# A change to a kernel

A Trainium2 kernel in raw Bass. Each change is traced through the code before it is run; then its result is given, and at the end why.

## The inputs

From the reference program:

~~~python
D_MODEL = 1024
BATCH = 1
SEQ = 1024
DEPTH = 1
DEC_BATCH = 8
DEC_SEQ = 8
PAST_LEN = 1024
PAGE_SIZE = 128
D_RNN = D_MODEL
N_RNN_BLOCKS = 8
RNN_BLOCK = D_RNN // N_RNN_BLOCKS
CONV_W = 4
RG_C = 8.0
N_HEADS = 8
HEAD_DIM = 64
KV_DIM = 2 * HEAD_DIM
D_ATTN = N_HEADS * KV_DIM
D_FF = 3 * D_MODEL
FFN_CONV_W = 3
N_BUCKETS = 32
MAX_DISTANCE = 128
Q_BLOCK = 128
EPS = 1e-6
D_IN = D_RNN + 3 * D_ATTN + 2 * D_MODEL
kernel_name = 'hawk_diffattn_gated_merge_convffn_step'
~~~

The reference program's inputs, by name, type and shape:

~~~text
x_prompt: float32 [1, 1024, 1024]
x_sample: float32 [8, 8, 1024]
cache_k: float32 [1, 80, 128, 8, 128]
cache_v: float32 [1, 80, 128, 8, 128]
page_table: int32 [8, 8]
state_rglru_h: float32 [1, 8, 1024]
state_rglru_conv: float32 [1, 8, 3, 1024]
state_ffn_conv: float32 [1, 8, 2, 6144]
w_in: float32 [1, 1024, 6144]
conv_w: float32 [1, 4, 1024]
conv_b: float32 [1, 1024]
rg_w_a: float32 [1, 8, 128, 128]
rg_b_a: float32 [1, 1024]
rg_w_x: float32 [1, 8, 128, 128]
rg_b_x: float32 [1, 1024]
rg_a_param: float32 [1, 1024]
lambda_q1: float32 [1, 64]
lambda_k1: float32 [1, 64]
lambda_q2: float32 [1, 64]
lambda_k2: float32 [1, 64]
subln_g: float32 [1, 128]
rel_bias: float32 [32, 8]
w_out: float32 [1, 1024, 1024]
norm_attn: float32 [1, 1024]
norm_ffn: float32 [1, 1024]
w_up: float32 [1, 1024, 6144]
ffn_conv_w: float32 [1, 3, 6144]
ffn_conv_b: float32 [1, 6144]
w_down: float32 [1, 3072, 1024]
norm_final: float32 [1024]
~~~

## The kernel

This version passes the check below. Parts that the changes do not touch are left out, as marked.

~~~python
import math
from contextlib import ExitStack, contextmanager
import numpy as np
import concourse.bass as bass
from concourse import mybir
F32 = mybir.dt.float32
F32R = mybir.dt.float32r
I32 = mybir.dt.int32
ALU = mybir.AluOpType
ACT = mybir.ActivationFunctionType
D = 1024
SEQ = 1024
DEC_B, DEC_T = 8, 8
NS = DEC_B * DEC_T
NTOK = SEQ + NS
PAST, PAGE = 1024, 128
NPAGES = PAST // PAGE
H, HD = 8, 64
# ... lines 19 to 21 left out
FCONV_W = 3
N_BUCKETS, MAX_DIST = 32, 128
EPS = 1e-6
RG_C = 8.0
LAMBDA_INIT = 0.8 - 0.6 * math.exp(-0.3 * 0)
KT = D // 128
NT = 9
# ... lines 29 to 31 left out
U0 = PAST + DEC_T - 1
UW = 432
NU = 3 * UW
BW = SEQ + 128
NKEYS = PAST + DEC_T
ROW = {}
# ... lines 38 to 42 left out
NROW = _at
FROW = FCONV_W + 1 + DEC_B * (FCONV_W - 1)
# ... lines 45 to 63 left out
    return bass.AP(tensor=ap.tensor, offset=ap.offset, ap=[[0, parts], [1, n]])
def front(nc, sb, sem, ins, c):
# ... lines 66 to 83 left out
    sp_t = sb("sp_t", [128, 6, KT], F32)
    ps = c.ps
    x_in = [sem(f"n1_x_in{t}") for t in range(NT)]
    g_in = sem("n1_g_in")
    eps_set = sem("n1_eps_set")
    ssq_done = sem("n1_ssq_done")
    std_done = sem("n1_std_done")
    inv_done = sem("n1_inv_done")
    xn_done = sem("n1_xn_done")
    xt_done = sem("n1_t_done")
    hi_done = sem("n1_hi_done")
    lo_done = sem("n1_lo_done")
    frow_in = sem("frow_in")
    fprm_t = sem("fprm_t")
    fprm_sb = sem("fprm_sb")
    fprm_out = sem("fprm_out")
    prm_in = sem("prm_in")
    tab_in = sem("tab_in")
    lam_in = sem("lam_in")
    sub_in = sem("sub_in")
    id_zero = sem("id_zero")
    id_done = sem("id_done")
    fills = sem("fills")
    prm_t = sem("prm_t")
    rows_mm = sem("rows_mm")
    rows_sb = sem("rows_sb")
    rows_out = sem("rows_out")
    chain = sem("setup_chain")
    s_lsum = sem("s_lsum")
    s_lexp = sem("s_lexp")
    s_nl = sem("s_nl")
    s_nlb = sem("s_nlb")
    s_abs = sem("s_abs")
    s_e = sem("s_e")
    s_w = sem("s_w")
    s_ln = sem("s_ln")
    a_view = c.prm[:, :, ROW["rg_a_param"][0]]
    xp, xsm = flat(ins["x_prompt"]), flat(ins["x_sample"])
    def rows(t):
        return NS if t == NT - 1 else 128
    with nc.Block() as block:
        @block.sync
        def _(sp):
            def load_x(t):
                src = xsm[:, :] if t == NT - 1 else xp[128 * t:128 * (t + 1), :]
                sp.dma_start(xt[0:rows(t), t, :], src).then_inc(x_in[t], 16)
            load_x(0)
            for i, name in enumerate(("lambda_q1", "lambda_k1", "lambda_q2", "lambda_k2")):
                sp.dma_start(lam[:, i, :], ins[name]).then_inc(lam_in, 16)
            sp.dma_start(g[:, :], broadcast_row(ins["norm_attn"], 128)).then_inc(g_in, 16)
            load_x(1)
            load_x(2)
            for name in ("conv_w", "conv_b", "rg_b_a", "rg_b_x", "rg_a_param"):
                r, n = ROW[name]
                sp.dma_start(prow[r:r + n, :], flat(ins[name])).then_inc(prm_in, 16)
            r, n = ROW["h0"]
            sp.dma_start(prow[r:r + n, :], flat(ins["state_rglru_h"])).then_inc(prm_in, 16)
            r, n = ROW["conv_state"]
            sp.dma_start(prow[r:r + n, :], flat(ins["state_rglru_conv"])).then_inc(prm_in, 16)
            load_x(3)
            sp.dma_start(oh[:, :], ins["bucket_onehot"]).then_inc(tab_in, 16)
            sp.dma_start(rel[0:N_BUCKETS, :], ins["rel_bias"]).then_inc(tab_in, 16)
# ... lines 146 to 160 stand in the diff
        @block.gpsimd
        def _(pool):
            pool.memset(c.ident[:, :], 0.0).then_inc(id_zero, 1)
# ... lines 164 to 169 stand in the diff
                n, u = rows(t), t % 2
                pe.wait_ge(xn_done, t + 1)
                for q in range(2):
                    if t >= 2:
                        pe.wait_ge(lo_done, 2 * (t - 2) + q + 1)
                    for k in range(4):
                        last = pe.transpose(ps[:, 2 * u + q, 128 * k:128 * k + n],
                                            xn[0:n, u, 512 * q + 128 * k:512 * q + 128 * (k + 1)],
                                            c.ident[0:n, 0:n])
                    last.then_inc(xt_done, 1)
            pe.wait_ge(id_done, 1)
            tile(0)
            tile(1)
            pe.wait_ge(prm_in, 16 * 7)
            for k in range(KT):
                last = pe.transpose(ps[:, 4, NROW * k:NROW * (k + 1)], prow[:, 128 * k:128 * (k + 1)],
                                    c.ident[0:NROW, 0:NROW])
            last.then_inc(prm_t, 1)
            tile(2)
            pe.wait_ge(tab_in, 32)
            pe.wait_ge(fills, 3)
            for i in range(3):
                last = pe.matmul(ps[0:H, 5 + i, 0:UW], rel[:, :], oh[:, UW * i:UW * (i + 1)],
                                 start=True, stop=True)
            last.then_inc(rows_mm, 1)
            tile(3)
            pe.wait_ge(s_nl, 1)
# ... lines 197 to 202 stand in the diff
            for k in range(2 * half):
# ... lines 204 to 211 stand in the diff
            act.wait_ge(s_lsum, 1)
            act.activation(lexp[:, :], lsum[:, :], ACT.Exp).then_inc(s_lexp, 1)
            act.wait_ge(eps_set, 1)
            def ssq(t):
                n = rows(t)
                act.wait_ge(x_in[t], 16)
                act.activation(junk[0:n, :], xt[0:n, t, :], ACT.Square,
                               accum_out=st[0:n, t, 0:1]).then_inc(ssq_done, 1)
                act.wait_ge(ssq_done, t + 1)
                act.activation(st[0:n, t, 1:2], st[0:n, t, 0:1], ACT.Sqrt, bias=eps[0:n, :],
                               scale=1.0 / D).then_inc(std_done, 1)
            def high(t):
                n, u = rows(t), t % 2
                for q in range(2):
                    act.wait_ge(xt_done, 2 * t + q + 1)
                    act.activation(c.h_hi[:, 4 * q:4 * q + 4, 128 * t:128 * t + n],
                                   ps[:, 2 * u + q, :].rearrange("p (k n) -> p k n", k=4)[:, :, 0:n],
                                   ACT.Copy).then_inc(hi_done, 1)
            ssq(0)
            ssq(1)
            for t in range(NT):
# ... lines 233 to 253 stand in the diff
            def link(ins_):
                n_[0] += 1
                ins_.then_inc(chain, 1)
                dve.wait_ge(chain, n_[0])
            dve.memset(eps[:, :], EPS).then_inc(eps_set, 1)
            dve.memset(rel[N_BUCKETS:N_BUCKETS + 1, :], NEG).then_inc(fills, 1)
            dve.memset(ones_row[:, :], 1.0).then_inc(fills, 1)
            dve.memset(c.ones[:, :], 1.0).then_inc(fills, 1)
            dve.sem_inc(c.wlo_done, 6)
            dve.wait_ge(lam_in, 64)
            link(dve.tensor_tensor(lprod[:, :, :], lam[:, 0:4:2, :], lam[:, 1:4:2, :], ALU.mult))
            dve.reduce_sum(lsum[:, :], lprod[:, :, :], mybir.AxisListType.X).then_inc(s_lsum, 1)
            dve.wait_ge(g_in, 16)
            def gain(t):
                n, u = rows(t), t % 2
                dve.wait_ge(std_done, t + 1)
                dve.reciprocal(st[0:n, t, 2:3], st[0:n, t, 1:2]).then_inc(inv_done, 1)
# ... lines 271 to 285 left out
            for t in range(NT):
                low(t)
                if t + 2 < NT:
                    gain(t + 2)
                if t == 1:
# ... lines 291 to 296 stand in the diff
                       .then_inc(rows_sb, 1)
# ... lines 298 to 312 stand in the diff
            for grp in (XR, K_):
# ... lines 314 to 333 stand in the diff
    ("G", 2), ("TR", K_, 1), ("SM", 0), ("P", Q_, 1), ("TW", 0, 0), ("QK", 1), ("SM", 1), ("TR", V_, 0), ("GE",),
    ("P", V_, 1), ("TW", 1, 0), ("QK", 2), ("SM", 2), ("GS",), ("TR", V_, 1), ("P", K_, 2), ("PV", 0),
    ("TW", 2, 0), ("QK", 3), ("SM", 3), ("GM",), ("P", Q_, 2), ("W", GA), ("TR", K_, 2), ("SS", 0),
    ("TW", 3, 0), ("QK", 4), ("SM", 4), ("GC",), ("W", GB), ("P", V_, 2), ("PV", 1),
    ("TW", 4, 0), ("QK", 5), ("TW", 4, 1), ("SM", 5), ("TR", V_, 2), ("SS", 1), ("P", GA, 0),
# ... lines 339 to 361 left out
def heads(nc, sb, sem, ins, outs, c):
# ... lines 363 to 410 left out
    rg_in = sem("rg_in")
    bias_in = sem("bias_in")
    rghi_done = sem("rghi_done")
    rglo_done = sem("rglo_done")
    ring_done = sem("ring_done")
    ring_free = [sem("ring_free0"), sem("ring_free1")]
    t_done = sem("ht_done")
    t_free = sem("t_free")
    qk_done = sem("qk_done")
    ttr_done = sem("ttr_done")
    nmx_done = sem("nmx_done")
    exp_done = sem("exp_done")
    w_done = sem("w_done")
    wthi_done = sem("wthi_done")
    pv_done = sem("pv_done")
    sq_done = sem("sq_done")
    ss_done = sem("ss_done")
    rst_done = sem("rst_done")
    on_done = sem("on_done")
    khi_done = sem("khi_done")
    klo_done = sem("klo_done")
    qhi_done = sem("qhi_done")
    qlo_done = sem("qlo_done")
    vf_done = sem("vf_done")
    row_done = sem("row_done")
    vhi_done = sem("vhi_done")
    rows_out = [sem("rows_out0"), sem("rows_out1")]
    ga_done = sem("ga_done")
    gb_done = sem("gb_done")
    xr_done = sem("xr_done")
    hp_done = sem("hp_done")
    xc_done = sem("xc_done")
    xchi_done = sem("xchi_done")
    xclo_done = sem("xclo_done")
    r_done = sem("r_done")
    ta_done = sem("ta_done")
    m2_done = sem("m2_done")
    m_done = sem("m_done")
    y_done = sem("y_done")
    st_done = sem("st_done")
    pe_settled = sem("pe_settled")
    dve_settled = sem("dve_settled")
    sp_settled = sem("sp_settled")
    str_done = sem("str_done")
    st_out = sem("st_out")
    mg_done = sem("mg_done")
    mg_out = sem("mg_out")
    setup_done = sem("heads_fill")
    dve_chain = sem("dve_chain")
    act_chain = sem("act_chain")
# ... lines 461 to 465 left out
    def now(f, per, i):
# ... lines 467 to 477 left out
    def place(g):
        return g + 6 if g < 2 else g
    def turns(eng, body):
        with eng.Fori(0, H - 1) as f:
# ... lines 482 to 487 stand in the diff
            v_rows = outs["v_rows_prompt"].rearrange("o b (t p) h n -> p (o b t) h n", p=128)
            k_new = outs["k_rows_sample"].rearrange("o b t h n -> (o b t) h n")
            v_new = outs["v_rows_sample"].rearrange("o b t h n -> (o b t) h n")
            def load_w(f, g):
                col = 128 * f + (COL0[g % 6] + 128 * (g // 6))
                sp.dma_start(w_raw[:, g % 2, :, :], w_in[:, :, bass.ds(col, 128)]).then_inc(raw_in[g % 2], 16)
            def load_rg(f):
                for i, name in enumerate(("rg_w_a", "rg_w_x")):
                    sp.dma_start(rg_raw[:, i, :], ins[name][0, bass.ds(f, 1), :, :]
                                 .rearrange("a p n -> p (a n)")).then_inc(rg_in, 16)
            def body(f, last):
                if not last:
                    sp.wait_ge(c.tiles_out, 16 * 3)
                sp.wait_ge(ttr_done, prev(f, 16, 15))
                sp.dma_start(bias[:, :], c.bias_tiles_dram[bass.ds(f, 1), :, :]
                             .rearrange("a p n -> p (a n)")).then_inc(bias_in, 16)
                m = 0
                for s in TURN:
# ... lines 506 to 510 left out
                    if s[0] == "RW" and not last:
                        sp.wait_ge(rglo_done, cur(f, 1, 0))
                        sp.sem_inc(sp_settled, 1)
                        load_rg(f + 1)
                    if s[0] == "TR":
                        big, new = (k_rows, k_new) if s[1] == K_ else (v_rows, v_new)
                        sp.wait_ge(row_done, now(f, 6, m))
                        sp.sem_inc(sp_settled, 1)
                        b0 = CHUNKS[s[2]][0] // 128
                        nb = PROMPT_OF[s[2]] // 128
                        sp.dma_start(big[:, b0:b0 + nb, bass.ds(f, 1), :].rearrange("p t h n -> p t (h n)"),
                                     rows[:, m % 2, 0:nb, :]).then_inc(rows_out[m % 2], 16)
                        if s[2] == 2:
                            sp.dma_start(new[:, bass.ds(f, 1), :].rearrange("p h n -> p (h n)"),
                                         rows[0:NS, m % 2, 2, :]).then_inc(rows_out[m % 2], 16)
                        m += 1
                    if s[0] == "ST":
                        sp.wait_ge(str_done, now(f, 1, 0))
                        at = 0
                        for name, n in (("rglru_h_prompt", 1), ("rglru_h_sample", DEC_B),
                                        ("rglru_conv_prompt", 3), ("rglru_conv_sample", 3 * DEC_B)):
                            sp.dma_start(flat(outs[name])[:, bass.ds(128 * f, 128)], st_rows[at:at + n, :])\
                              .then_inc(st_out, 16)
                            at += n
                    if s[0] == "FG":
                        sp.wait_ge(mg_done, now(f, 1, 0))
                        sp.dma_start(c.merged_dram[bass.ds(f, 1), :, :].rearrange("a p n -> p (a n)"),
                                     mg[:, :]).then_inc(mg_out, 16)
            sp.sem_inc(mg_out, 16)
            sp.sem_inc(st_out, 64)
            for u in range(2):
                sp.sem_inc(rows_out[u], 64)
            load_rg(0)
# ... lines 544 to 549 stand in the diff
            for u in range(2):
                sp.wait_ge(rows_out[u], 64 * (H + 1))
        @block.scalar
        def _(act):
            act.sem_inc(rst_done, 4)
            act.wait_ge(setup_done, 2)
            def split_w(f, g):
                act.wait_ge(raw_in[g % 2], 48 * f + 16 * (g // 2) + 16)
                if g >= 3:
                    act.wait_ge(ring_done, cur(f, NRING, RING[("P", g - 3, 2)]))
                else:
                    act.wait_ge(ring_done, prev(f, NRING, RING[("P", g + 3, 2)]))
                act.activation(w_hi[:, g % 3, :, :], w_raw[:, g % 2, :, :], ACT.Copy).then_inc(whi_done, 1)
            def body(f, last):
                chain = [0]
                def link(ins_):
                    chain[0] += 1
                    ins_.then_inc(act_chain, 1)
                    act.wait_ge(act_chain, ACT_LINKS * f + chain[0])
                m = 0
                for s in TURN:
                    if s[0] == "W" and not (last and s[1] in (XR, K_)):
                        split_w(f, place(s[1]))
                    elif s[0] == "RW":
                        act.wait_ge(rg_in, 32 * f + 32)
                        act.wait_ge(ring_done, prev(f, NRING, RING[("G", 2, "i")]))
                        act.activation(rg_hi[:, :, :], rg_raw[:, :, :], ACT.Copy).then_inc(rghi_done, 1)
                    elif s[0] == "P":
# ... lines 578 to 587 left out
                        elif g == Q_:
                            act.activation(q_hi[:, off:off + np_], src[:, 0:np_], ACT.Copy,
                                           scale=HD ** -0.5).then_inc(qhi_done, 1)
# ... lines 591 to 681 left out
                    elif s[0] == "TW":
                        j, part = s[1:]
# ... lines 684 to 705 left out
        def _(dve):
# ... lines 707 to 723 left out
                def link(ins_):
                    chain[0] += 1
                    ins_.then_inc(dve_chain, 1)
                    dve.wait_ge(dve_chain, DVE_LINKS * f + chain[0])
# ... lines 728 to 898 left out
        def _(pe):
# ... lines 900 to 902 left out
            def body(f, last):
                for s in TURN:
# ... lines 905 to 945 left out
                    elif s[0] == "QK":
# ... lines 947 to 951 left out
                        for i in range(2):
                            part = slice(64 * i, 64 * i + 64)
# ... lines 954 to 959 left out
                    elif s[0] == "TW":
                        j, part = s[1:]
# ... lines 962 to 992 left out
def sampled(nc, sb, sem, ins, outs, c):
# ... lines 994 to 1023 left out
    tab_in = sem("ptab_in")
    const_in = sem("s_const_in")
    k_in = [sem("k_in0"), sem("k_in1")]
    v_in = [sem(f"v_in{u}") for u in range(2)]
    vn_in = sem("vn_in")
    ga_in = sem("ga_in")
    s_fill = sem("s_fill")
    tk_done = sem("tk_done")
    kthi_done = sem("kthi_done")
    ktlo_done = sem("ktlo_done")
    ktn_hi = sem("ktn_hi")
    ktn_lo = sem("ktn_lo")
    qdhi_done = sem("qdhi_done")
    qdlo_done = sem("qdlo_done")
    qkh_done = sem("qkh_done")
    ttr_done = sem("s_ttr_done")
    nmx_done = sem("s_nmx_done")
    exp_done = sem("s_exp_done")
    c_done = sem("c_done")
    vhi_done = sem("s_vhi_done")
    vlo_done = sem("s_vlo_done")
    vnhi_done = sem("vnhi_done")
    vnlo_done = sem("vnlo_done")
    pt_done = sem("pt_done")
    pthi_done = sem("pthi_done")
    ptlo_done = sem("ptlo_done")
    pv_done = sem("s_pv_done")
    o2_done = sem("o2_done")
    ot_done = sem("ot_done")
    ots_done = sem("ots_done")
    sq_done = sem("s_sq_done")
    ss_done = sem("s_ss_done")
    rst_done = sem("s_rst_done")
    mgn_done = sem("mgn_done")
    mgn_out = sem("mgn_out")
    pe_settled = sem("s_pe_settled")
    dve_settled = sem("s_dve_settled")
    chain = sem("s_chain")
    achain = sem("s_achain")
# ... lines 1063 to 1065 left out
        with eng.Fori(1, 3) as i:
            for u in range(2):
                body(2 * i + u, u)
        for b in range(6, DEC_B + 2):
            body(b, b % 2)
# ... lines 1071 to 1076 stand in the diff
            sp.dma_start(sel[:, :], ins["pair_select"]).then_inc(const_in, 16)
            sp.dma_start(sbias[:, :], c.sbias_dram.rearrange("a p n -> p (a n)")).then_inc(const_in, 16)
            sp.dma_start(mg[:, :, :], c.merged_dram[:, :, SEQ:NTOK].rearrange("h p n -> p h n")).then_inc(ga_in, 16)
            sp.wait_ge(tab_in, 16)
            def page_of(b, n):
                return sp.value_load(ptab[0:1, bass.ds(NPAGES * b + n, 1)], min_val=0,
                                     max_val=ins["cache_k"].shape[1] - 1)
            def load(page, pool, dst, done):
                sp.dma_start(dst, pool[0, bass.ds(page, 1), :, :, :].rearrange("a p h n -> p (a h n)"))\
                  .then_inc(done, 16)
            def load_k(b, u, used=None):
                for n in range(NPAGES):
                    page = page_of(b, n)
                    if n == 0 and used is not None:
                        sp.wait_ge(tk_done, used)
                    load(page, ins["cache_k"], k_raw[:, u, n, :], k_in[u])
            load_k(0, 0)
            v_new = outs["v_rows_sample"].rearrange("o b t h n -> (o b t) (h n)")
            def body(b, u):
                if has(b, 1):
                    bv = b - 1
                    def load_v(lo, hi):
                        for n in range(lo, hi):
# ... lines 1100 to 1102 left out
                            load(page, ins["cache_v"], v_raw[:, n % 2, :], v_in[n % 2])
                    load_v(0, 2)
                    if not (isinstance(b, int) and bv == 0):
                        sp.wait_ge(vnlo_done, bv)
# ... lines 1107 to 1116 left out
        def _(pe):
# ... lines 1118 to 1180 left out
        def _(act):
            act.wait_ge(s_fill, 4)
            def queries(b):
                for m in range(2):
                    part = slice(64 * m, 64 * m + 64)
# ... lines 1186 to 1235 left out
        def _(dve):
            n_ = [0]
            def link(ins_):
                n_[0] += 1
                ins_.then_inc(chain, 1)
                dve.wait_ge(chain, n_[0])
# ... lines 1242 to 1249 left out
            def queries(b):
                for m in range(2):
                    part = slice(64 * m, 64 * m + 64)
# ... lines 1253 to 1313 left out
def out_projection(nc, sb, sem, ins, c):
# ... lines 1315 to 1324 left out
    raw_in = [sem("o_raw_in0"), sem("o_raw_in1")]
    x_in = [sem("o_x_in0"), sem("o_x_in1")]
    g_in = sem("o_g_in")
    eps_set = sem("o_eps_set")
    hi_done = sem("o_hi_done")
    lo_done = sem("o_lo_done")
    mm_done = sem("o_mm_done")
    x2_done = sem("x2_done")
    ssq_done = sem("o_ssq_done")
    std_done = sem("o_std_done")
    inv_done = sem("o_inv_done")
    xn_done = sem("o_xn_done")
    t_done = sem("o_t_done")
    h2hi_done = sem("h2hi_done")
    h2lo_done = sem("h2lo_done")
    merged = c.merged_dram.rearrange("k p n -> p k n")
    xp, xs = flat(ins["x_prompt"]), flat(ins["x_sample"])
    def all_turns(eng, body):
        body(0, 0)
        with eng.Fori(0, 3) as i:
            body(2 * i + 1, 1)
            body(2 * i + 2, 0)
        for t in range(7, 10):
            body(t, t % 2)
# ... lines 1349 to 1354 stand in the diff
            w_out = ins["w_out"].rearrange("o (k p) n -> p (o k) n", p=128)
            def pieces():
                for k in range(KT):
                    if k >= 1:
                        sp.wait_ge(lo_done, k)
                    sp.dma_start(raw[:, (k + 1) % 2, :, :].rearrange("p k n -> p (k n)"), w_out[:, k, :])\
                      .then_inc(raw_in[(k + 1) % 2], 16)
            def body(t, u):
                if isinstance(t, int) and t > 8:
                    return
                n = nrow(t)
                if not (isinstance(t, int) and t == 0):
                    sp.wait_ge(lo_done, KT + t - 1)
                sp.dma_start(raw[:, u, :, 0:n], merged[:, :, bass.ds(128 * t, n)]).then_inc(raw_in[u], 16)
                src = xs[:, :] if n == NS else xp[bass.ds(128 * t, 128), :]
                sp.dma_start(c.x2[0:n, bass.ds(t, 1), :].rearrange("p a n -> p (a n)"), src).then_inc(x_in[u], 16)
                if isinstance(t, int) and t == 0:
                    pieces()
            all_turns(sp, body)
        @block.scalar
        def _(act):
            act.wait_ge(eps_set, 1)
            def split(t, u):
                n = nrow(t)
                act.wait_ge(raw_in[u], 16 if isinstance(t, int) and t == 0 else 8 * (t - u) + 64 + 16)
                act.wait_ge(mm_done, t + 1)
                act.activation(m_hi[:, u, :, 0:n], raw[:, u, :, 0:n], ACT.Copy).then_inc(hi_done, 1)
            split(0, 0)
            for k in range(KT):
                act.wait_ge(raw_in[(k + 1) % 2], 16 * ((k + 1) // 2 + 1))
                act.activation(w_hi[:, k, :], raw[:, (k + 1) % 2, :, :].rearrange("p k n -> p (k n)"), ACT.Copy)\
                   .then_inc(hi_done, 1)
            def body(t, u):
                if not (isinstance(t, int) and t > 7):
                    split(t + 1, 1 - u)
                if not (isinstance(t, int) and t == 0):
                    s, v = t - 1, 1 - u
                    for q in range(2):
                        n = NS if isinstance(t, int) and t == 9 else 128
                        act.wait_ge(t_done, 2 * s + q + 5)
                        act.activation(c.h2_hi[:, 4 * q:4 * q + 4, bass.ds(128 * s, n)],
                                       ps[:, 4 + 2 * v + q, :].rearrange("p (k n) -> p k n", k=4)[:, :, 0:n],
                                       ACT.Copy).then_inc(h2hi_done, 1)
                if not (isinstance(t, int) and t > 8):
                    n = nrow(t)
                    act.wait_ge(x2_done, t + 3)
                    act.wait_ge(t_done, 2 * t + 2)
                    act.activation(xn[0:n, u, :], c.x2[0:n, bass.ds(t, 1), :].rearrange("p a n -> p (a n)"),
                                   ACT.Square, accum_out=st[0:n, u, 0:1]).then_inc(ssq_done, 1)
                    act.wait_ge(ssq_done, t + 1)
                    act.activation(st[0:n, u, 1:2], st[0:n, u, 0:1], ACT.Sqrt, bias=eps[0:n, :],
                                   scale=1.0 / D).then_inc(std_done, 1)
            all_turns(act, body)
        @block.vector
        def _(dve):
# ... lines 1410 to 1412 left out
            def split(t, u):
                n = nrow(t)
                dve.wait_ge(hi_done, 1 if isinstance(t, int) and t == 0 else KT + t + 1)
                dve.tensor_tensor(m_lo[:, u, :, 0:n], raw[:, u, :, 0:n], m_hi[:, u, :, 0:n].bitcast(F32),
                                  ALU.subtract).then_inc(lo_done, 1)
# ... lines 1418 to 1450 left out
        def _(pe):
            pe.sem_inc(mm_done, 2)
            pe.sem_inc(t_done, 4)
            def body(t, u):
                if not (isinstance(t, int) and t > 8):
                    n = nrow(t)
                    pe.wait_ge(lo_done, 1 if isinstance(t, int) and t == 0 else KT + t + 1)
                    pe.wait_ge(x2_done, t + 1)
                    for k in range(KT):
                        if isinstance(t, int) and t == 0:
                            pe.wait_ge(lo_done, k + 2)
                        for hf in range(2):
                            cols = slice(512 * hf, 512 * (hf + 1))
                            for i, (m, w) in enumerate(((m_hi, w_hi), (m_hi, w_lo), (m_lo, w_hi))):
                                last = pe.matmul(ps[0:n, 2 * u + hf, :], m[:, u, k, 0:n], w[:, k, cols],
                                                 start=(k == 0 and i == 0), stop=(k == KT - 1 and i == 2))
                    last.then_inc(mm_done, 1)
                if not (isinstance(t, int) and t == 0):
                    s, v = t - 1, 1 - u
                    n = NS if isinstance(t, int) and t == 9 else 128
                    pe.wait_ge(xn_done, s + 1)
                    pe.wait_ge(h2lo_done, 2 * s + 2)
                    for q in range(2):
                        for k in range(4):
                            last = pe.transpose(ps[:, 4 + 2 * v + q, 128 * k:128 * k + n],
                                                xn[0:n, v, 512 * q + 128 * k:512 * q + 128 * (k + 1)],
                                                c.ident[0:n, 0:n])
                        last.then_inc(t_done, 1)
            all_turns(pe, body)
# ... lines 1480 to 1482 left out
def mixer(nc, sb, sem, ins, outs, c):
# ... lines 1484 to 1499 left out
    g_in = sem("y_g_in")
    eps_set = sem("y_eps_set")
    ssq_done = sem("y_ssq_done")
    std_done = sem("y_std_done")
    inv_done = sem("y_inv_done")
    yn_done = sem("y_yn_done")
# ... lines 1506 to 1511 left out
    prm = sb("f_prm", [128, 2, FROW], F32)
    raw_in = [sem(f"f_raw_in{u}") for u in range(3)]
    prm_in = sem("f_prm_in")
    prm_done = sem("f_prm_done")
    whi_done = sem("f_whi_done")
    wlo_done = sem("f_wlo_done")
    dhi_done = sem("dhi_done")
    dlo_done = sem("dlo_done")
    up_done = sem("up_done")
    y_done = sem("f_y_done")
    cv_done = sem("cv_done")
    gl_done = sem("gl_done")
    av_done = sem("av_done")
    ahi_done = sem("ahi_done")
    alo_done = sem("alo_done")
    stc_done = sem("f_stc_done")
    st_t = sem("f_st_t")
    pe_settled = sem("f_pe_settled")
    sp_settled = sem("f_sp_settled")
    str_done = sem("f_str_done")
    st_out = sem("f_st_out")
    dn_done = sem("dn_done")
    add_done = sem("add_done")
    chain = sem("f_chain")
# ... lines 1536 to 1565 left out
    with nc.Block() as block:
# ... lines 1567 to 1669 left out
        def _(act):
# ... lines 1671 to 1696 left out
            def body(f):
                e = r = 0
                for s in turn:
# ... lines 1700 to 1713 left out
                    elif s[0] == "U":
# ... lines 1715 to 1724 left out
                        act.activation(yc[:, e % 3, 0:n], ps[:, e % 6, 0:n], ACT.Identity,
                                       bias=prm[:, p, FCONV_W:FCONV_W + 1],
                                       scale=prm[:, p, FCONV_W - 1:FCONV_W]).then_inc(y_done, 1)
# ... lines 1728 to 1746 left out
        def _(dve):
# ... lines 1748 to 1759 left out
            def add(f):
# ... lines 1761 to 1785 left out
            def body(f):
                n_ = [0]
                def link(ins_):
                    n_[0] += 1
                    ins_.then_inc(chain, 1)
                    dve.wait_ge(chain, LINKS * f + n_[0])
                e = m = r = 0
                for s in turn:
# ... lines 1794 to 1805 left out
                    elif s[0] == "U":
# ... lines 1807 to 1831 left out
                        else:
# ... lines 1833 to 1835 left out
                            for out_, in_, k in ((ys[:, :, 1:], xs[:, :, 0:DEC_T - 1], 1),
                                                 (ys[:, :, 2:], xs[:, :, 0:DEC_T - 2], 0),
                                                 (ys[:, :, 0:2], state, 0), (ys[:, :, 0:1], state[:, :, 1:2], 1)):
                                link(dve.scalar_tensor_tensor(out=out_, in0=in_, scalar=w[k], in1=out_,
                                                              op0=ALU.mult, op1=ALU.add))
# ... lines 1841 to 1843 left out
                            dve.tensor_copy(stc[:, m, 2:NST].rearrange("p (b t) -> p b t", b=DEC_B),
                                            xs[:, :, DEC_T - 2:DEC_T]).then_inc(stc_done, 1)
                            dve.wait_ge(stc_done, 2 * GF * f + m + 1)
                            m += 1
                        dve.sem_inc(cv_done, 1)
                        if p == 1:
                            dve.wait_ge(gl_done, 3 * GF * f + 3 * j + cc + 1)
                            dve.tensor_tensor(y[:, 0:n], y[:, 0:n], gl[:, off:off + n], ALU.mult).then_inc(av_done, 1)
# ... lines 1852 to 1859 left out
            add(NG - 1)
# ... lines 1861 to 1863 left out
          "norm_ffn", "w_up", "ffn_conv_w", "ffn_conv_b", "w_down", "norm_final"]
OUTPUTS = [("y_prompt", (1, SEQ, D)), ("y_sample", (DEC_B, DEC_T, D)),
           ("k_rows_prompt", (1, 1, SEQ, H, KV)), ("v_rows_prompt", (1, 1, SEQ, H, KV)),
           ("k_rows_sample", (1, DEC_B, DEC_T, H, KV)), ("v_rows_sample", (1, DEC_B, DEC_T, H, KV)),
           ("rglru_h_prompt", (1, 1, D)), ("rglru_h_sample", (1, DEC_B, D)),
# ... lines 1869 to 1874 stand in the diff
    c = Shared()
    c.bias_rows_dram = nc.dram_tensor("bias_rows_dram", (H, NU), F32, kind="Internal").ap()
    c.bias_tiles_dram = nc.dram_tensor("bias_tiles_dram", (H, 128, BW), F32, kind="Internal").ap()
    c.fprm_dram = nc.dram_tensor("fprm_dram", (128, 2 * DFF // 128 * FROW), F32, kind="Internal").ap()
    c.sbias_dram = nc.dram_tensor("sbias_dram", (1, 128, NKEYS), F32, kind="Internal").ap()
    c.merged_dram = nc.dram_tensor("merged_dram", (H, 128, NTOK), F32, kind="Internal").ap()
    with ExitStack() as whole:
# ... lines 1882 to 1899 stand in the diff
        c.raw_in = [whole.enter_context(nc.semaphore(f"raw_in{u}")) for u in range(2)]
        c.whi_done = whole.enter_context(nc.semaphore("whi_done"))
        c.wlo_done = whole.enter_context(nc.semaphore("wlo_done"))
        c.ident = sb("ident", [128, 128], F32)
        c.ones = sb("ones", [128, 128], F32)
        c.prm = sb("prm", [128, KT, NROW + 1], F32)
# ... lines 1906 to 1910 left out
        upto_merge = ExitStack()
        c.q_new = scope(upto_merge)("q_new", [128, H, NS], F32)
        c.k_new = scope(upto_merge)("k_new", [128, H, NS], F32)
        c.gb_new = scope(upto_merge)("gb_new", [128, H, NS], F32)
        with ExitStack() as part:
            c.h_hi = scope(part)("h_hi", [128, KT, NTOK], F32R)
            c.h_lo = scope(part)("h_lo", [128, KT, NTOK], F32R)
            c.w_in = ins["w_in"].rearrange("o (k p) n -> p (o k) n", p=128)
# ... lines 1919 to 1939 stand in the diff
def kernel(**inputs):
    import concourse.bacc as bacc
    from concourse.bass_utils import run_bass_kernel_spmd
    nc = bacc.Bacc("TRN2", target_bir_lowering=False, num_devices=1)
    arrays, ins, outs = {}, {}, {}
# ... lines 1945 to 1948 left out
    for name, a in arrays.items():
        ins[name[3:]] = nc.dram_tensor(name, a.shape, mybir.dt.from_np(a.dtype), kind="ExternalInput").ap()
    for name, shape in OUTPUTS:
        outs[name] = nc.dram_tensor("out_" + name, shape, F32, kind="ExternalOutput").ap()
    build(nc, ins, outs)
    r = run_bass_kernel_spmd(nc, [arrays], core_ids=[0])
    return tuple(r.results[0]["out_" + name] for name, _ in OUTPUTS)
~~~

## The check

Each version is built for the chip and then run in the instruction-level simulator with its race detector on. The run must end, and the outputs must be finite and agree with the reference within bounds. A version can fail by a data race, a semaphore race, a deadlock, NaN or inf, wrong values, a read of memory that it has not written, or a refusal by the build. The simulator fills memory that was never written with NaN and refuses most reads of bytes that still belong to an earlier tile. The race detector takes semaphore waits and drains, with what follows from them, as order. Queue order serves between TensorE's matmuls and transposes, except in the row-tile case below; on another engine it does not order a compute instruction's write after an earlier compute instruction's read, whatever the distance. It also counts as data races, when nothing orders them, two engines on one PSUM bank and 32-partition quadrant, reads included; two matmuls from different row tiles of one tiling mode into one bank and quadrant; and two Pool instructions in which different Q7 cores both read or both write the same 16 partitions, the cores being counted from each operand's start partition. A wait on an engine's compute instruction covers its earlier compute instructions. Most reads of SBUF or PSUM bytes last written under another tensor's name are refused, padding included.

## Change 1, to the kernel above

~~~diff
--- before.py
+++ after.py
@@ -146,15 +146,18 @@
             load_x(4)
             load_x(5)
             sp.dma_start(c.gsub[:, :], ins["subln_g"].rearrange("o p -> p o")).then_inc(sub_in, 16)
+            for t in range(6, NT):
+                load_x(t)
             sp.dma_start(frow[0:FCONV_W, :], flat(ins["ffn_conv_w"])).then_inc(frow_in, 16)
             sp.dma_start(frow[FCONV_W:FCONV_W + 1, :], flat(ins["ffn_conv_b"])).then_inc(frow_in, 16)
             sp.dma_start(frow[FCONV_W + 1:FROW, :], flat(ins["state_ffn_conv"])).then_inc(frow_in, 16)
-            for t in range(6, NT):
-                load_x(t)
             for grp in (XR, K_):
                 sp.dma_start(c.w_raw[:, grp, :, :], c.w_in[:, :, COL0[grp]:COL0[grp] + 128]).then_inc(c.raw_in[grp], 16)
             sp.wait_ge(rows_sb, 1)
             sp.dma_start(c.bias_rows_dram, bias_rows[:, :]).then_inc(rows_out, 16)
+            sp.wait_ge(rows_out, 16)
+            sp.dma_start(c.bias_tiles_dram, bass.AP(tensor=c.bias_rows_dram.tensor, offset=U0 - (BW - 256),
+                                                    ap=[[NU, H], [-1, 128], [1, BW]])).then_inc(c.tiles_out, 16)
             sp.wait_ge(fprm_sb, 1)
             sp.dma_start(c.fprm_dram, fprm[:, :]).then_inc(fprm_out, 16)
             sp.wait_ge(fprm_out, 16)
@@ -164,6 +167,8 @@
             pool.wait_ge(id_zero, 1)
             pool.affine_select(out=c.ident[:, :], in_=c.ident[:, :], compare_op=ALU.not_equal, fill=1.0,
                                base=0, pattern=[[-1, 128]], channel_multiplier=1).then_inc(id_done, 1)
+            for s in c.next_sems.values():
+                pool.sem_clear(s)
         @block.tensor
         def _(pe):
             def tile(t):
@@ -197,6 +202,7 @@
             pe.matmul(ps[:, 4, 480:481], ones_row[:, :], ltmp[:, 1:2], start=True, stop=True).then_inc(s_nlb, 1)
             tile(4)
             tile(5)
+            tile(6)
             pe.wait_ge(frow_in, 48)
             pe.wait_ge(rows_sb, 1)
             half = DFF // 128
@@ -204,8 +210,8 @@
                 last = pe.transpose(ps[:, 5 + k // half, FROW * (k % half):FROW * (k % half + 1)],
                                     frow[:, 128 * k:128 * (k + 1)], c.ident[0:FROW, 0:FROW])
             last.then_inc(fprm_t, 1)
-            for t in range(6, NT):
-                tile(t)
+            tile(7)
+            tile(8)
         @block.scalar
         def _(act):
             act.sem_inc(c.whi_done, 6)
@@ -233,21 +239,14 @@
                 if t + 2 < NT:
                     ssq(t + 2)
                 high(t)
+                if t == 2:
+                    act.wait_ge(s_abs, 1)
+                    act.activation(sp_t[:, 1, :], sp_t[:, 0, :], ACT.Exp, scale=-1.0).then_inc(s_e, 1)
+                    act.wait_ge(s_w, 1)
+                    act.activation(sp_t[:, 3, :], sp_t[:, 2, :], ACT.Ln).then_inc(s_ln, 1)
             for grp in (XR, K_):
                 act.wait_ge(c.raw_in[grp], 16)
                 act.activation(c.w_hi[:, grp, :, :], c.w_raw[:, grp, :, :], ACT.Copy).then_inc(c.whi_done, 1)
-            act.wait_ge(s_abs, 1)
-            act.activation(sp_t[:, 1, :], sp_t[:, 0, :], ACT.Exp, scale=-1.0).then_inc(s_e, 1)
-            act.wait_ge(s_w, 1)
-            act.activation(sp_t[:, 3, :], sp_t[:, 2, :], ACT.Ln).then_inc(s_ln, 1)
-            act.wait_ge(rows_out, 16)
-            rows_t = c.bias_rows_dram.tensor
-            act.dma_start(c.bias_tiles_dram, bass.AP(tensor=rows_t, offset=U0 - (BW - 256),
-                                                     ap=[[NU, H], [-1, 128], [1, BW]])).then_inc(c.tiles_out, 16)
-            by_map = c.sbias_dram.rearrange("o (h m t) n -> m (o h) t n", h=H, m=2)
-            for m in range(2):
-                act.dma_start(by_map[m], bass.AP(tensor=rows_t, offset=DEC_T - 1,
-                                                 ap=[[NU, H], [-1, DEC_T], [1, NKEYS]])).then_inc(c.tiles_out, 16)
         @block.vector
         def _(dve):
             n_ = [0]
@@ -291,6 +290,8 @@
                     dve.wait_ge(prm_t, 1)
                     link(dve.tensor_copy(c.prm[:, :, 0:NROW],
                                          ps[:, 4, 0:NROW * KT].rearrange("p (k r) -> p k r", k=KT)))
+                    link(dve.tensor_scalar(sp_t[:, 5, :], a_view, -1.0, None, ALU.mult))
+                    dve.tensor_tensor(sp_t[:, 0, :], sp_t[:, 5, :], a_view, ALU.max).then_inc(s_abs, 1)
                 if t == 2:
                     dve.wait_ge(rows_mm, 1)
                     dve.tensor_copy(bias_rows[:, :].rearrange("h (i n) -> h i n", i=3), ps[0:H, 5:8, 0:UW])\
@@ -298,15 +299,28 @@
                     dve.wait_ge(s_lexp, 1)
                     link(dve.tensor_tensor(ltmp[:, 0:1], lexp[:, 1:2], lexp[:, 0:1], ALU.subtract))
                     dve.tensor_scalar(ltmp[:, 1:2], ltmp[:, 0:1], -LAMBDA_INIT, None, ALU.add).then_inc(s_nl, 1)
+                if t == 3:
+                    dve.wait_ge(s_e, 1)
+                    dve.tensor_scalar(sp_t[:, 2, :], sp_t[:, 1, :], 1.0, None, ALU.add).then_inc(s_w, 1)
+                    dve.wait_ge(s_ln, 1)
+                    link(dve.tensor_scalar(sp_t[:, 4, :], sp_t[:, 2, :], -1.0, None, ALU.add))
+                    link(dve.tensor_scalar(sp_t[:, 0, :], sp_t[:, 4, :], 0.0, None, ALU.is_equal))
+                    link(dve.tensor_scalar(sp_t[:, 4, :], sp_t[:, 4, :], 1e-30, None, ALU.max))
+                    link(dve.reciprocal(sp_t[:, 4, :], sp_t[:, 4, :]))
+                    link(dve.tensor_tensor(sp_t[:, 4, :], sp_t[:, 4, :], sp_t[:, 3, :], ALU.mult))
+                    link(dve.tensor_tensor(sp_t[:, 4, :], sp_t[:, 4, :], sp_t[:, 0, :], ALU.add))
+                    link(dve.tensor_tensor(sp_t[:, 4, :], sp_t[:, 4, :], sp_t[:, 1, :], ALU.mult))
+                    link(dve.tensor_scalar(sp_t[:, 5, :], sp_t[:, 5, :], 0.0, None, ALU.max))
+                    link(dve.tensor_tensor(sp_t[:, 4, :], sp_t[:, 4, :], sp_t[:, 5, :], ALU.add))
+                    dve.tensor_scalar(a_view, sp_t[:, 4, :], -RG_C, None, ALU.mult)
+                    dve.tensor_scalar(c.prm[:, :, NROW], sp_t[:, 4, :], RG_C, None, ALU.mult)
                 if t == 4:
                     dve.wait_ge(s_nlb, 1)
                     dve.tensor_copy(c.neglam[:, :], ps[:, 4, 480:481])
                     dve.wait_ge(sub_in, 16)
                     link(dve.tensor_scalar(c.gsub_half[:, :], c.gsub[:, :], 0.5 * (1.0 - LAMBDA_INIT), None, ALU.mult))
                     dve.tensor_scalar(c.gsub[:, :], c.gsub[:, :], 1.0 - LAMBDA_INIT, None, ALU.mult)
-                    link(dve.tensor_scalar(sp_t[:, 5, :], a_view, -1.0, None, ALU.mult))
-                    dve.tensor_tensor(sp_t[:, 0, :], sp_t[:, 5, :], a_view, ALU.max).then_inc(s_abs, 1)
-                if t == 6:
+                if t == 7:
                     dve.wait_ge(fprm_t, 1)
                     dve.tensor_copy(fprm[:, :].rearrange("p (a n) -> p a n", a=2), ps[:, 5:7, 0:DFF // 128 * FROW])\
                        .then_inc(fprm_sb, 1)
@@ -314,20 +328,6 @@
                 dve.wait_ge(c.whi_done, 7 + grp)
                 dve.tensor_tensor(c.w_lo[:, grp, :, :], c.w_raw[:, grp, :, :],
                                   c.w_hi[:, grp, :, :].bitcast(F32), ALU.subtract).then_inc(c.wlo_done, 1)
-            dve.wait_ge(s_e, 1)
-            dve.tensor_scalar(sp_t[:, 2, :], sp_t[:, 1, :], 1.0, None, ALU.add).then_inc(s_w, 1)
-            dve.wait_ge(s_ln, 1)
-            link(dve.tensor_scalar(sp_t[:, 4, :], sp_t[:, 2, :], -1.0, None, ALU.add))
-            link(dve.tensor_scalar(sp_t[:, 0, :], sp_t[:, 4, :], 0.0, None, ALU.is_equal))
-            link(dve.tensor_scalar(sp_t[:, 4, :], sp_t[:, 4, :], 1e-30, None, ALU.max))
-            link(dve.reciprocal(sp_t[:, 4, :], sp_t[:, 4, :]))
-            link(dve.tensor_tensor(sp_t[:, 4, :], sp_t[:, 4, :], sp_t[:, 3, :], ALU.mult))
-            link(dve.tensor_tensor(sp_t[:, 4, :], sp_t[:, 4, :], sp_t[:, 0, :], ALU.add))
-            link(dve.tensor_tensor(sp_t[:, 4, :], sp_t[:, 4, :], sp_t[:, 1, :], ALU.mult))
-            link(dve.tensor_scalar(sp_t[:, 5, :], sp_t[:, 5, :], 0.0, None, ALU.max))
-            link(dve.tensor_tensor(sp_t[:, 4, :], sp_t[:, 4, :], sp_t[:, 5, :], ALU.add))
-            dve.tensor_scalar(a_view, sp_t[:, 4, :], -RG_C, None, ALU.mult)
-            dve.tensor_scalar(c.prm[:, :, NROW], sp_t[:, 4, :], RG_C, None, ALU.mult)
 TURN = [
     ("HP",), ("P", XR, 0), ("W", Q_), ("P", K_, 0), ("XH", 0), ("RW",), ("P", XR, 1), ("G", 0), ("TR", K_, 0),
     ("P", Q_, 0), ("XH", 1), ("P", XR, 2), ("W", V_), ("G", 1), ("QK", 0), ("P", K_, 1), ("XH", 2), ("P", V_, 0),
@@ -482,6 +482,10 @@
             body(f, False)
         body(H - 1, True)
     with nc.Block() as block:
+        @block.gpsimd
+        def _(pool):
+            for s in c.next_sems.values():
+                pool.sem_clear(s)
         @block.sync
         def _(sp):
             k_rows = outs["k_rows_prompt"].rearrange("o b (t p) h n -> p (o b t) h n", p=128)
@@ -544,6 +548,10 @@
             for g in (XR, K_):
                 sp.wait_ge(wlo_done, 7 + g)
                 load_w(0, g + 2)
+            by_map = c.sbias_dram.rearrange("o (h m t) n -> m (o h) t n", h=H, m=2)
+            for m in range(2):
+                sp.dma_start(by_map[m], bass.AP(tensor=c.bias_rows_dram.tensor, offset=DEC_T - 1,
+                                                ap=[[NU, H], [-1, DEC_T], [1, NKEYS]])).then_inc(c.tiles_out, 16)
             turns(sp, body)
             sp.wait_ge(mg_out, 16 * (H + 1))
             sp.wait_ge(st_out, 64 * (H + 1))
@@ -1071,6 +1079,10 @@
     def has(b, d):
         return not isinstance(b, int) or 0 <= b - d < DEC_B
     with nc.Block() as block:
+        @block.gpsimd
+        def _(pool):
+            for s in c.next_sems.values():
+                pool.sem_clear(s)
         @block.sync
         def _(sp):
             sp.dma_start(ptab[:, :], ins["page_table"].rearrange("(o b) n -> o (b n)", o=1)).then_inc(tab_in, 16)
@@ -1349,6 +1361,10 @@
     def nrow(t):
         return NS if isinstance(t, int) and t == 8 else 128
     with nc.Block() as block:
+        @block.gpsimd
+        def _(pool):
+            for s in c.next_sems.values():
+                pool.sem_clear(s)
         @block.sync
         def _(sp):
             sp.dma_start(g[:, :], broadcast_row(ins["norm_ffn"], 128)).then_inc(g_in, 16)
@@ -1869,6 +1885,30 @@
            ("rglru_conv_prompt", (1, 1, CONV_W - 1, D)), ("rglru_conv_sample", (1, DEC_B, CONV_W - 1, D)),
            ("ffn_conv_prompt", (1, 1, FCONV_W - 1, 2 * DFF)),
            ("ffn_conv_sample", (1, DEC_B, FCONV_W - 1, 2 * DFF))]
+FRONT_SEMS = (
+    "n1_x_in0 n1_x_in1 n1_x_in2 n1_x_in3 n1_x_in4 n1_x_in5 n1_x_in6 n1_x_in7 n1_x_in8 n1_g_in n1_eps_set "
+    "n1_ssq_done n1_std_done n1_inv_done n1_xn_done n1_t_done n1_hi_done n1_lo_done frow_in fprm_t fprm_sb "
+    "fprm_out prm_in tab_in lam_in sub_in id_zero id_done fills prm_t rows_mm rows_sb rows_out setup_chain "
+    "s_lsum s_lexp s_nl s_nlb s_abs s_e s_w s_ln").split()
+HEADS_SEMS = (
+    "rg_in bias_in rghi_done rglo_done ring_done ring_free0 ring_free1 ht_done t_free qk_done ttr_done "
+    "nmx_done exp_done w_done wthi_done pv_done sq_done ss_done rst_done on_done khi_done klo_done qhi_done "
+    "qlo_done vf_done row_done vhi_done rows_out0 rows_out1 ga_done gb_done xr_done hp_done xc_done xchi_done "
+    "xclo_done r_done ta_done m2_done m_done y_done st_done pe_settled dve_settled sp_settled str_done st_out "
+    "mg_done mg_out heads_fill dve_chain act_chain").split()
+SAMPLED_SEMS = (
+    "ptab_in s_const_in k_in0 k_in1 v_in0 v_in1 vn_in ga_in s_fill tk_done kthi_done ktlo_done ktn_hi ktn_lo "
+    "qdhi_done qdlo_done qkh_done s_ttr_done s_nmx_done s_exp_done c_done s_vhi_done s_vlo_done vnhi_done "
+    "vnlo_done pt_done pthi_done ptlo_done s_pv_done o2_done ot_done ots_done s_sq_done s_ss_done s_rst_done "
+    "mgn_done mgn_out s_pe_settled s_dve_settled s_chain s_achain").split()
+OUT_SEMS = (
+    "o_raw_in0 o_raw_in1 o_x_in0 o_x_in1 o_g_in o_eps_set o_hi_done o_lo_done o_mm_done x2_done o_ssq_done "
+    "o_std_done o_inv_done o_xn_done o_t_done h2hi_done h2lo_done").split()
+MIXER_SEMS = (
+    "y_g_in y_eps_set y_ssq_done y_std_done y_inv_done y_yn_done y_out0 y_out1 y_out2 f_raw_in0 f_raw_in1 "
+    "f_raw_in2 f_prm_in f_prm_done f_whi_done f_wlo_done dhi_done dlo_done up_done f_y_done cv_done gl_done "
+    "av_done ahi_done alo_done f_stc_done f_st_t f_pe_settled f_sp_settled f_str_done f_st_out dn_done "
+    "add_done f_chain").split()
 class Shared:
     pass
 def build(nc, ins, outs):
@@ -1882,18 +1922,9 @@
         def scope(stack):
             return lambda name, shape, dt: stack.enter_context(nc.sbuf_tensor(name, shape, dt))
         @contextmanager
-        def semaphores():
+        def semaphores(names):
             with ExitStack() as stack:
-                mine = []
-                def sem(name):
-                    mine.append(stack.enter_context(nc.semaphore(name)))
-                    return mine[-1]
-                yield sem
-                with nc.Block() as block:
-                    @block.gpsimd
-                    def _(pool):
-                        for s in mine:
-                            pool.sem_clear(s)
+                yield {name: stack.enter_context(nc.semaphore(name)) for name in names}
         sb = scope(whole)
         c.ps = whole.enter_context(nc.psum_tensor("ps", [128, 8, 512], F32))
         c.tiles_out = whole.enter_context(nc.semaphore("tiles_out"))
@@ -1919,21 +1950,39 @@
             c.w_raw = scope(part)("w_raw", [128, 2, KT, 128], F32)
             c.w_hi = scope(part)("w_hi", [128, 3, KT, 128], F32R)
             c.w_lo = scope(part)("w_lo", [128, 3, KT, 128], F32R)
-            with ExitStack() as inner, semaphores() as sem:
-                front(nc, scope(inner), sem, ins, c)
-            with ExitStack() as inner, semaphores() as sem:
-                heads(nc, scope(inner), sem, ins, outs, c)
-        with ExitStack() as part, semaphores() as sem:
-            sampled(nc, scope(part), sem, ins, outs, c)
+            stages = [ExitStack() for _ in range(5)]
+            def begin(i, names):
+                return stages[i].enter_context(semaphores(names))
+            now = begin(0, FRONT_SEMS)
+            with nc.Block() as block:
+                @block.gpsimd
+                def _(pool):
+                    for s in now.values():
+                        pool.sem_clear(s)
+            c.next_sems = begin(1, HEADS_SEMS)
+            with ExitStack() as inner:
+                front(nc, scope(inner), now.get, ins, c)
+            stages[0].close()
+            now, c.next_sems = c.next_sems, begin(2, SAMPLED_SEMS)
+            with ExitStack() as inner:
+                heads(nc, scope(inner), now.get, ins, outs, c)
+            stages[1].close()
+        with ExitStack() as part:
+            now, c.next_sems = c.next_sems, begin(3, OUT_SEMS)
+            sampled(nc, scope(part), now.get, ins, outs, c)
+            stages[2].close()
         upto_merge.close()
         with ExitStack() as part:
             c.x2 = scope(part)("x2", [128, NT, D], F32)
             c.h2_hi = scope(part)("h2_hi", [128, KT, NTOK], F32R)
             c.h2_lo = scope(part)("h2_lo", [128, KT, NTOK], F32R)
-            with ExitStack() as inner, semaphores() as sem:
-                out_projection(nc, scope(inner), sem, ins, c)
-            with ExitStack() as inner, semaphores() as sem:
-                mixer(nc, scope(inner), sem, ins, outs, c)
+            now, c.next_sems = c.next_sems, begin(4, MIXER_SEMS)
+            with ExitStack() as inner:
+                out_projection(nc, scope(inner), now.get, ins, c)
+            stages[3].close()
+            with ExitStack() as inner:
+                mixer(nc, scope(inner), c.next_sems.get, ins, outs, c)
+            stages[4].close()
 MIXER_LINKS = 102
 DVE_LINKS_HEADS = 56
 ACT_LINKS_HEADS = 8
~~~

### Trace

1. The diff, hunk by hunk.
 - SP, front: `load_x(6..8)` moves ahead of the three `frow` loads. The `c.bias_tiles_dram` DMA moves here from ACT, behind `rows_out` 16, and increments `c.tiles_out`.
 - Pool, front: clears `c.next_sems` after `affine_select`.
 - PE, front: `tile(6)` now precedes the `frow` transposes into banks 5 and 6; `tile(7)` and `tile(8)` follow.
 - ACT, front: the Exp and Ln on `sp_t` (`s_abs`, `s_e`, `s_w`, `s_ln`) move from behind the tile loop into `if t == 2`. Its three DMAs go.
 - DVE, front: `s_abs` work moves from t == 4 to t == 1; the `s_e`/`s_w`/`s_ln` chain moves from the tail to t == 3; the `fprm` copy moves from t == 6 to t == 7.
 - Heads: Pool clears the next semaphores; SP issues the two `sbias_dram` DMAs (`tiles_out`).
 - Sampled and out-projection: Pool clears the next semaphores.
 - Build: semaphore name lists, overlapping stages, explicit closes.

2. SP in the front. Could the tiles DMA read `bias_rows_dram` too early? `sp.wait_ge(rows_out, 16)` stands between the write and the read, and the full 16 means that the data has landed, as the Trainium skill's "DMA: Bandwidth & Descriptors" states. `x_in[t]` is one semaphore per tile, so moving loads 6 to 8 changes no count. The `frow` total stays at 48.

3. `tiles_out` totals 16 from the front plus 2 × 16 from heads, which is 48. SP in heads waits `16 * 3` inside `body`, after both DMAs were issued ahead of `turns(sp, body)`. That wait also covers `sbias_dram` before the sampled stage reads it on the same queue. The heads DMAs read `bias_rows_dram`, landed by step 2. This closes.

4. PE and banks. The `frow` transposes write banks 5 and 6, last read by the DVE copy that increments `rows_sb`; `pe.wait_ge(rows_sb, 1)` orders them. `tile(6)` uses u = 0, banks 0 and 1, and waits for `lo_done` 9 and 10, that is `low(4)`, and for `xn_done` 7, from `gain(6)` at DVE t = 4. `tile(7)` waits for `lo_done` 12 and `xn_done` 8, both from DVE t = 5. `tile(8)` needs `low(6)` and `gain(8)`, both at t = 6. DVE waits for `fprm_t` only at t = 7, and PE issues those transposes before `tile(7)`. This move by itself makes no cycle.

5. DVE at t == 1. `link` on the copy to `c.prm` completes before `a_view` is read, and `link` on `sp_t[:, 5, :]` completes before `max` reads it. `prm_t` comes from PE after `tile(1)` and `prm_in` 112. `low(1)` and `gain(3)` need ACT no further than its t = 1 trip. So `s_abs` reaches 1 without anything from ACT t = 2.

6. ACT loop by hand, with `std_done` values.
 - Before the loop: `ssq(0)`, `ssq(1)`, giving `std_done` 2.
 - t = 0: `ssq(2)` gives 3, then `high(0)`.
 - t = 1: `ssq(3)` gives 4, then `high(1)`; `hi_done` is 4.
 - t = 2: `ssq(4)` gives 5, then `high(2)`; `hi_done` is 6. Next comes the new block: `act.wait_ge(s_abs, 1)`, which step 5 satisfies, Exp with `s_e` 1, then `act.wait_ge(s_w, 1)`.
 - t = 3 would begin with `ssq(5)`, giving 6, and then `high(3)`. Both stand behind the `s_w` wait on the same engine.

7. Who increments `s_w`, and when? Only `dve.tensor_scalar(sp_t[:, 2, :], sp_t[:, 1, :], 1.0, None, ALU.add).then_inc(s_w, 1)` does, in `if t == 3`. DVE loop by hand:
 - Before trip t the printed order is `low(t)`, `if t + 2 < NT: gain(t + 2)`, and then the `if t == ...` blocks.
 - t = 0: `low(0)`, `gain(2)` waiting `std_done` 3.
 - t = 1: `low(1)`, `gain(3)` waiting 4, then the `prm` work and `s_abs`.
 - t = 2: `low(2)`, `gain(4)` waiting 5, which `ssq(4)` supplies, then `rows_sb` and `s_nl`. `rows_mm` needs `tile(2)`, `tab_in` and `fills`, all independent of ACT t = 3.
 - t = 3: `low(3)`, then `gain(5)`, whose printed line is `dve.wait_ge(std_done, t + 1)` with t = 5, so 6. Only afterwards does the `if t == 3` block run.

8. Can `std_done` reach 6 before `s_w`? The printed increment of `std_done` is the Sqrt in `ssq`, once per tile. By step 6 ACT has run `ssq` for tiles 0 to 4 only, so the value is 5. `ssq(5)` is behind `act.wait_ge(s_w, 1)`. DVE cannot pass `std_done >= 6` and never issues the increment of `s_w`. Each engine waits for the other.

9. Could another route release one side? `low` and the rest of `gain` are among the left-out lines 271 to 285. If `low(3)` waits for `hi_done` from `high(3)`, DVE stops even earlier, but the finding does not need it, because the `std_done` wait is printed. PE cannot help: it increments neither `std_done` nor `s_w`. In the earlier version the ACT waits stood after the whole tile loop, so DVE's tail could meet the one on `s_w`. No loop parity or data value affects the cycle; it occurs on every schedule.

10. Semaphore lists. The front's list carries all 42 names used there. The heads list contains the printed names, `heads_fill`, `dve_chain` and `act_chain` included; the sampled and out lists match as well. For the mixer, `y_out0` to `y_out2` fall in left-out lines. At most two stages are live, about 52 + 41 plus the shared ones, under the 256 on the core, of which some are reserved.

11. Clears. The next stage's semaphores are cleared in one block and first used in the next. Sampled semaphores may reuse front ids, and the front's waits lie in an earlier block. The order rests on the end of `nc.Block`, on which the separate clear block relied too; its body is not printed. No printed line shows a clear beside a wait on the same live semaphore. In any case every such reuse comes after the front, which does not finish.

12. Weighing. The bias DMA moves, the PE reordering and the name lists close on printed lines. The cycle in steps 6 to 8 is certain and lies in the first stage: ACT at t = 2 on `s_w`, DVE at t = 3 at or before its wait for `std_done` 6. PE then stalls for later tiles and SP for `fprm_sb`. Nothing earlier in the front was found to race or to read unwritten bytes. The forecast is a deadlock.

Verdict before the run: it deadlocks (chance of passing: 2 in 100).

### Result

The version deadlocked.

~~~text
DeadlockException: Deadlock detected!
simulate(): machine quiescent with 21 timeline(s) still parked — deadlock:
  core 0 I-143: parked on SemWait { wait: SyncWait { sync_type: semaphore, id: 125, ant_name: Some("fprm_sb"), wait_mode: sem_ge_imm, wait_value: Some(1), wait_reg: None }, receive_overhead_ns: 0 }
  core 0 I-275: parked on SemWait { wait: SyncWait { sync_type: semaphore, id: 119, ant_name: Some("n1_xn_done"), wait_mode: sem_ge_imm, wait_value: Some(6), wait_reg: None }, receive_overhead_ns: 12 }
  core 0 I-409: parked on SemWait { wait: SyncWait { sync_type: semaphore, id: 145, ant_name: Some("s_w"), wait_mode: sem_ge_imm, wait_value: Some(1), wait_reg: None }, receive_overhead_ns: 8 }
[cut]
~~~

## Trying a fix

Steps 6 to 8 found this cycle. The message shows `s_w` at 1 for ACT; `n1_xn_done` 6 is PE in `tile(5)`, starved by the blocked `gain(5)`, and `fprm_sb` 1 is SP. ACT's block must follow `ssq(5)`, so its trip becomes t == 3.

~~~diff
--- before.py
+++ after.py
@@ -240,5 +240,5 @@
                     ssq(t + 2)
                 high(t)
-                if t == 2:
+                if t == 3:
                     act.wait_ge(s_abs, 1)
                     act.activation(sp_t[:, 1, :], sp_t[:, 0, :], ACT.Exp, scale=-1.0).then_inc(s_e, 1)
~~~

ACT now runs `ssq(5)` and `high(3)` before it waits for `s_w`. That gives `std_done` 6 and `hi_done` 8, so DVE can finish `low(3)` and `gain(5)` and reach its t == 3 block; `tile(3)` needs only `gain(3)` and `low(1)`. The `s_e`, `s_w`, `s_ln` exchange then closes. No count or space changes. The remaining risk is a fault in the later stages, chiefly the overlapped semaphore clears, that the deadlock hid. Chance of passing: 88 in 100.

The patched version passed the check.

The run confirms that the cycle is gone and the later stages pass; it was not run on a chip. The fault is cured; Exp and Ln start one trip later. "must follow `ssq(5)`" is too strong: with ACT's block left at t == 2, the `s_w` increment in DVE's t == 2 block, ahead of both `low(3)` and `gain(5)`, would also break this cycle. A place between `low(3)` and `gain(5)` would do only if `low(3)`, whose lines are left out, does not wait for `high(3)`. "starved by the blocked `gain(5)`" rests on left-out lines: DVE may have stopped in `low(3)`. The clears and bias DMAs were not tested alone.

## Why change 1 failed

The deciding rule comes from the code: each engine here meets its waits in the order of its stream, so a wait can never be met when its only increment stands behind another wait that only a later instruction of the first waiting engine can satisfy. Before the change ACT's waits stood after the whole tile loop, with every `ssq` already issued. The Trainium skill's "Debugging Trainium Hangs" lists unsatisfiable waits as a cause of hangs, so a chip would hang too; not run.

The trace in hindsight. The trace's forecast of a deadlock was right, and steps 6 to 8 decided it. Step 10 names the wrong pair for the peak of live semaphores: front and heads together are 42 + 52 = 94, one more than heads and sampled at 52 + 41 = 93. Step 9 touched the left-out `low` only as a condition; the result does not settle whether DVE stopped in `low(3)` or `gain(5)`. Step 11 left the overlapped clears open, with the block's end unprinted; the patched version keeps them, so the check accepts them there, while the chip is not run. It also keeps the moved bias DMAs, the PE order and the name lists of steps 2 to 4 and 10.

To carry over. When a two-way handshake between engines is moved from behind a software-pipelined loop into it, compare the trip of each wait with the trip of its increment, counting the prefetch (`ssq(t + 2)`, `gain(t + 2)`) that stands in front of each.
